# A change to a kernel

A Trainium2 kernel in Tile. Each change is traced through the code before it is run; then its result is given, and at the end why.

## The inputs

From the reference program:

~~~python
D_MODEL = 1024
BATCH = 1
SEQ = 512
DEPTH = 2
N_META = 16
N_A = DEPTH // 2
N_B = DEPTH - N_A
N_HEADS = 8
HEAD_DIM = D_MODEL // N_HEADS
D_FF = 2816
CONV_WIDTH = 3
BLOCK = 128
PAD = (-N_META) % BLOCK
LN_EPS = 1e-5
DEEPNORM_ALPHA = (2 * DEPTH) ** 0.25
DEEPNORM_BETA = (8 * DEPTH) ** -0.25
NEG_INF = -1e30
kernel_name = "yoco_shortconv_fox_macaron_deepnorm"
_drawn_inputs = setup_inputs
def setup_inputs(seed: int = 0) -> dict:
    key = jax.random.key(seed)
    ks = jax.random.split(key, 20)
    f32 = jnp.float32
    def nrm(k, shape, scale):
        return jax.random.normal(k, shape, f32) * scale
    d_s = D_MODEL ** -0.5
    f_s = D_FF ** -0.5
    x = nrm(ks[0], (BATCH, SEQ, D_MODEL), 1.0)
    meta = nrm(ks[1], (N_META, D_MODEL), 1.0)
    ffn1_wg = nrm(ks[2], (DEPTH, D_MODEL, D_FF), d_s)
    ffn1_wu = nrm(ks[3], (DEPTH, D_MODEL, D_FF), d_s)
    ffn1_wd = nrm(ks[4], (DEPTH, D_FF, D_MODEL), f_s * DEEPNORM_BETA)
    ffn2_wg = nrm(ks[5], (DEPTH, D_MODEL, D_FF), d_s)
    ffn2_wu = nrm(ks[6], (DEPTH, D_MODEL, D_FF), d_s)
    ffn2_wd = nrm(ks[7], (DEPTH, D_FF, D_MODEL), f_s * DEEPNORM_BETA)
    ln_gain = 1.0 + nrm(ks[8], (DEPTH, 3, D_MODEL), 0.02)
    ln_bias = nrm(ks[9], (DEPTH, 3, D_MODEL), 0.02)
    conv_w_in = nrm(ks[10], (N_A, D_MODEL, 3 * D_MODEL), d_s)
    conv_w = nrm(ks[11], (N_A, CONV_WIDTH, D_MODEL), CONV_WIDTH ** -0.5)
    conv_w_out = nrm(ks[12], (N_A, D_MODEL, D_MODEL), d_s * DEEPNORM_BETA)
    w_k = nrm(ks[13], (D_MODEL, D_MODEL), d_s)
    w_v = nrm(ks[14], (D_MODEL, D_MODEL), d_s * DEEPNORM_BETA)
    w_f = nrm(ks[15], (D_MODEL, N_HEADS), d_s * 0.5)
    kv_w = jnp.concatenate([w_k, w_v, w_f], axis=1)
    f_bias = 3.0 + nrm(ks[16], (N_HEADS,), 0.5)
    attn_w_q = nrm(ks[17], (N_B, D_MODEL, D_MODEL), d_s)
    attn_w_o = nrm(ks[18], (N_B, D_MODEL, D_MODEL), d_s * DEEPNORM_BETA)
    return {"x": x, "meta": meta,
            "ffn1_wg": ffn1_wg, "ffn1_wu": ffn1_wu, "ffn1_wd": ffn1_wd,
            "ffn2_wg": ffn2_wg, "ffn2_wu": ffn2_wu, "ffn2_wd": ffn2_wd,
            "ln_gain": ln_gain, "ln_bias": ln_bias,
            "conv_w_in": conv_w_in, "conv_w": conv_w, "conv_w_out": conv_w_out,
            "kv_w": kv_w, "f_bias": f_bias,
            "attn_w_q": attn_w_q, "attn_w_o": attn_w_o}
def setup_inputs(seed=0):
    import zlib
    import numpy as np
    out = dict(_drawn_inputs(seed))
    spreads = {}
    factors = {'meta': 10.935, 'f_bias': 26.624, 'attn_w_q': 2.986}
    for name, (base, spread) in spreads.items():
        noise = np.random.default_rng([zlib.crc32(name.encode()), seed]).standard_normal(out[name].shape)
        drawn = base * np.exp(spread * noise) if base else spread * noise
        out[name] = __import__('jax').numpy.asarray(drawn.astype(out[name].dtype))
    for name, factor in factors.items():
        out[name] = (out[name] * factor).astype(out[name].dtype)
    return out
~~~

## The kernel

This version passes the check below. Parts that the changes do not touch are left out, as marked.

~~~python
import math
from contextlib import ExitStack
import concourse.bass as bass
import concourse.tile as tile
from concourse import mybir
from concourse.masks import make_identity
from concourse._compat import with_exitstack
F32 = mybir.dt.float32
F32R = mybir.dt.float32r
I32 = mybir.dt.int32
AF = mybir.ActivationFunctionType
ALU = mybir.AluOpType
# ... lines 13 to 15 left out
P = 128
D = 1024
KD = D // P
S = 512
M = 16
T = S + M
FF = 2816
NF = FF // P
H = 8
DEPTH = 2
ALPHA = (2 * DEPTH) ** 0.25
# ... lines 27 to 35 stand in the diff
KH = KD // 2
@with_exitstack
def trunk_kernel(
    ctx: ExitStack,
    tc: tile.TileContext,
    x, meta,
    ffn1_wg, ffn1_wu, ffn1_wd, ffn2_wg, ffn2_wu, ffn2_wd,
    ln_gain, ln_bias, conv_w_in, conv_w, conv_w_out, kv_w, f_bias,
    attn_w_q, attn_w_o, out,
):
    nc = tc.nc
    cpool = ctx.enter_context(tc.tile_pool(name="cpool", bufs=1))
# ... lines 48 to 50 left out
    rawp = ctx.enter_context(tc.tile_pool(name="rawp", bufs=3))
    wp = ctx.enter_context(tc.tile_pool(name="wp", bufs=5))
    gup = ctx.enter_context(tc.tile_pool(name="gup", bufs=8))
    nrm = ctx.enter_context(tc.tile_pool(name="nrm", bufs=1))
    tiny = ctx.enter_context(tc.tile_pool(name="tiny", bufs=2))
    dram = ctx.enter_context(tc.tile_pool(name="dram", bufs=1, space=DRAM))
    psp = ctx.enter_context(tc.tile_pool(name="psp", bufs=8, space=PSUM))
    def psum(name):
        return psp.tile([P, 512], F32, tag="ps", name=name)
    def htile(name, dtype=F32R):
        return hid.tile([P, T], dtype, tag="h", name=name)
    def gtile(name, n=T, dtype=F32):
        return gup.tile([P, T + 2], dtype, tag="g", name=name)[:, :n]
    def xtile(name, dtype=F32R):
        return xp.tile([P, KH, HW], dtype, tag="x", name=name)
    ident = cpool.tile([P, P], F32, name="ident")
# ... lines 67 to 69 left out
    ones_all = cpool.tile([P, P], F32, name="ones_all")
# ... lines 71 to 77 left out
    vecs = cpool.tile([P, 120], F32, name="vecs")
    fbias = cpool.tile([H, 1], F32, name="fbias")
    cqT = cpool.tile([P, 4, H], F32, name="cqT")
    y = act.tile([P, KD, T], F32, name="y")
    k_dram = dram.tile([H, P, T], F32, name="k_dram")
    v_dram = dram.tile([H, P, 5 * P], F32, name="v_dram")
    c_dram = dram.tile([H, T], F32, name="c_dram")
# ... lines 85 to 94 stand in the diff
            a, b = (t[:, :n].rearrange("p (k n) -> p k n", k=shape[0]) for t in (wh, wl))
        nc.scalar.copy(a, src)
        nc.vector.tensor_tensor(b, src, a.bitcast(F32), ALU.subtract)
        return a, b
# ... lines 99 to 105 stand in the diff
                raw = rawp.tile([P, KD, 256], F32, tag="raw", name="raw")
                self.raw[g] = raw
                c = self.c0 + g * 256
                nc.sync.dma_start(
                    raw[:, :self.kn, :],
                    self.a[self.r0:self.r0 + self.kn * P, c:c + 256].rearrange("(k p) n -> p k n", p=P))
            return self.raw[g]
        def __call__(self, m):
            if m not in self.got:
                raw = self.load(m)
                g = m - m % 2
                if self.kn <= KH:
                    src = raw[:, :self.kn, :].rearrange("p k (j n) -> p j k n", j=2)
                    wh, wl = split_w(src, (2, self.kn, P))
                    for j in range(2):
# ... lines 121 to 131 stand in the diff
                raw = raw.rearrange("p (j k) n -> p j k n", j=2)
                self.raws[half] = raw
                for j, a in enumerate(self.aps):
                    nc.sync.dma_start(
                        raw[:, j], a[half * KH * P:(half + 1) * KH * P, :].rearrange(
                            "(k p) n -> p k n", p=P))
            return self.raws[half]
        def part(self, m, half):
            return self.load(half)[:, :, :, m * P:(m + 1) * P]
        def sums(self):
            if "s" in self.got:
                return
            s = wp.tile([P, KD * P], F32, tag="ws", bufs=1, name="s")
            s = s.rearrange("p (j k n) -> p j k n", j=2, k=KH)
            self.got["s"] = s
            a11, a21, a22 = self.part(0, 0), self.part(1, 0), self.part(1, 1)
            nc.vector.tensor_tensor(s, a21, a22, ALU.add)
            nc.vector.tensor_tensor(a21, a11, a21, ALU.add)
            nc.vector.tensor_tensor(a11, a11, s, ALU.add)
        def __call__(self, name):
            if name not in self.got:
                if name[0] == "s":
                    self.sums()
                if name == "s4":
# ... lines 156 to 165 stand in the diff
        waiting.append([n, fn])
    def tick():
        for entry in waiting:
            entry[0] -= 1
        due = [fn for n, fn in waiting if n <= 0]
        waiting[:] = [entry for entry in waiting if entry[0] > 0]
        for fn in due:
# ... lines 173 to 176 left out
    def gemms(jobs, ks, start=True, stop=True, chained=False):
        for k in ks:
            for ps, (wh, wl), (rh, rl) in jobs:
                for j, (a, b) in enumerate(((wl, rh), (wh, rl), (wh, rh))):
                    nc.tensor.matmul(
                        ps, lhsT=a[:, k, :], rhs=b(k),
                        start=start and k == ks[0] and j == 0,
                        stop=stop and k == ks[-1] and j == 2, skip_group_check=chained)
                tick()
    def run(units):
        gemms([job for jobs, _ in units for job in jobs], range(KD))
        for _, finish in units:
            finish()
    def split_x(dst_h, dst_l, src32):
        nc.scalar.copy(dst_h, src32)
        nc.vector.tensor_tensor(dst_l, src32, dst_h.bitcast(F32), ALU.subtract)
    class Plain:
        def __init__(self, layer):
            self.layer = layer
            self.q = {}
        def made(self, h, m):
            w = SPAN[self.layer][h][1]
            yv = cols(y, h, self.layer)
            key = (m // KH, h)
            if key not in self.q:
                self.q[key] = xtile("xh"), xtile("xl")
# ... lines 203 to 208 stand in the diff
                (lambda k, i=i: self.q[k // KH, h][i][:, k % KH, :w]) for i in range(2))
    class Mixed:
        def __init__(self, layer):
# ... lines 212 to 251 stand in the diff
        nc.vector.tensor_scalar(
            r.bitcast(I32), v.bitcast(I32), -0.5, 1597463007.0, ALU.mult, ALU.add)
        nc.vector.tensor_tensor(a, r, r, ALU.mult)
        nc.vector.scalar_tensor_tensor(a, a, -0.1875, v, ALU.mult, ALU.mult)
        nc.vector.scalar_tensor_tensor(r, a, 0.5625, r, ALU.add, ALU.mult)
        nc.vector.scalar_tensor_tensor(a, r, 64.0 / 9, r, ALU.mult, ALU.mult)
        nc.vector.tensor_tensor(v, v, a, ALU.mult)
        nc.vector.scalar_tensor_tensor(a, v, -10.0 / 3, v, ALU.add, ALU.mult)
        nc.vector.scalar_tensor_tensor(r, a, 5.0, r, ALU.add, ALU.mult)
# ... lines 261 to 267 stand in the diff
        def pre(self, h, scale):
            yv = cols(y, h, self.layer)
            w = yv.shape[2]
            first = nrm.tile([P, HW], F32R, tag="first", bufs=1, name="first")[:, :w]
            nc.scalar.copy(first, yv[:, 0, :])
            def shift():
                pc = psum("pc")[:, :w]
                nc.tensor.matmul(pc, lhsT=ones_pre, rhs=first, start=True, stop=True)
                if scale is None:
                    cb = pc.unsqueeze(1).broadcast_to([P, KD, w])
                    nc.vector.tensor_tensor(yv, yv, cb, ALU.subtract)
                else:
                    cb = pc.unsqueeze(1).broadcast_to([P, KD - 1, w])
                    nc.vector.tensor_tensor(yv[:, 0, :], yv[:, 0, :], pc, ALU.subtract)
                    nc.vector.scalar_tensor_tensor(
# ... lines 283 to 300 stand in the diff
        def post(self, h):
# ... lines 302 to 309 stand in the diff
            r, a = self.tmp(h, "r", 1), self.tmp(h, "a", 1)
            rsqrt(v, r, a)
# ... lines 312 to 318 stand in the diff
                for j in range(m, m + 2):
                    c = self.i * KD + j
                    nc.scalar.activation(
                        yv[:, j, :], yv[:, j, :], AF.Identity,
                        scale=vecs[:, c:c + 1], bias=vecs[:, 48 + c:49 + c])
                self.to.made(h, m)
    def lagged(n, head, layer, group=1, tail=0):
        seq = [[(m, h) for m in range(g, min(g + group, head))]
               for h in range(2) for g in range(0, head, group)]
# ... lines 328 to 333 stand in the diff
        else:
# ... lines 335 to 357 stand in the diff
        def __init__(self, quads, xs, outs):
            self.quads, self.xs, self.w = quads, xs, xs.w
            self.outs = outs
            self.t = {}
        def bank(self, name):
            self.t[name] = [psum(f"p{name}{j}")[:, :self.w] for j in range(2)]
        def product(self, bank, left, right, start):
            if start:
                self.bank(bank)
            wh, wl = self.quads(left)
            for j in range(2):
                gemms([(self.t[bank][j], (wh[:, j], wl[:, j]), self.xs[right])], range(KH),
                      start=start, chained=True)
        def out(self, j, m, h):
            if (j, m) not in self.t:
                self.t[j, m] = self.outs[j](m)
# ... lines 374 to 387 stand in the diff
            self.product("b", "s2", "t2", False)
            for j in range(2):
                nc.scalar.copy(self.out(j, 0, 1), self.t["b"][j])
        def p7(self):
            self.product("b", "s3", "t3", False)
# ... lines 393 to 419 stand in the diff
            finish(i, u)
            if after:
# ... lines 422 to 477 stand in the diff
    nc.gpsimd.dma_start(vr[96:120, :], conv_w[0].rearrange("j (m p) -> (j m) p", p=P))
# ... lines 479 to 506 stand in the diff
    def ztile(d, i, name):
        if i not in d:
            if i < 6:
                d[i] = htile(name)
            else:
                t = xtile(name).rearrange("p k c -> p (k c)")
                d[6], d[7] = t[:, :T], t[:, T:2 * T]
        return d[i]
    def conv_u(i, h):
        o, w = SPAN[0][h]
        pc, pv = (psum(n)[:, :w] for n in ("pcc", "pcv"))
        def finish():
            if h == 0:
                us[i] = gtile("us", T + 2)
                nc.gpsimd.memset(us[i][:, 0:2], 0.0)
            cs = gtile("cs", w)
            nc.scalar.copy(cs, pc)
            nc.vector.tensor_tensor(us[i][:, 2 + o:2 + o + w], cs, pv, ALU.mult)
        xo = xc.operands(h)
        return [(pc, w_in[1](i), xo), (pv, w_in[2](i), xo)], finish
    def conv_b(i, h):
        o, w = SPAN[0][h]
        pb = psum("pcb")[:, :w]
        def finish():
            u = us[i]
            tap = lambda j: vecs[:, 96 + j * KD + i:96 + j * KD + i + 1]
            z = gtile("z", w)
            nc.scalar.mul(z, u[:, o:o + w], tap(0))
            for j in (1, 2):
                nc.vector.scalar_tensor_tensor(
                    z, u[:, o + j:o + j + w], tap(j), z, ALU.mult, ALU.add)
            nc.vector.tensor_tensor(z, z, pb, ALU.mult)
            split_x(ztile(zh, i, "zh")[:, o:o + w], ztile(zl, i, "zl")[:, o:o + w], z)
        return [(pb, w_in[0](i), xc.operands(h))], finish
    for part, i, h in (
            (conv_u, 0, 0), (conv_u, 1, 0), (conv_b, 0, 0), (conv_u, 0, 1), (conv_b, 0, 1),
            (conv_u, 1, 1), (conv_b, 1, 0), (conv_b, 1, 1)):
# ... lines 544 to 553 left out
    xs2 = Mixed(0)
    ffn(0, ffn2_wg[0], ffn2_wu[0], ffn2_wd[0], 2, xs1, xs2)
    def turn_v(head, vT):
        vk, vm = gtile("vk", 4 * P), tiny.tile([M, P], F32, tag="vm", name="vm")
        pt = psum("pvt")
        for t in range(4):
            nc.tensor.transpose(
                out=pt[:, t * P:(t + 1) * P], in_=vT[:, t * P:(t + 1) * P], identity=ident)
        nc.vector.tensor_copy(vk, pt)
        pm = psum("pvm")
        nc.tensor.transpose(out=pm[:M, :P], in_=vT[:, 4 * P:T], identity=ident)
        nc.vector.tensor_copy(vm, pm[:M, :P])
        nc.gpsimd.dma_start(
# ... lines 567 to 579 stand in the diff
            return
        fr = tiny.tile([P, KD, H], F32, tag="fr", bufs=1, name="fr")
        nc.gpsimd.dma_start(fr, kv_w[:, 2 * D:2 * D + H].rearrange("(k p) n -> p k n", p=P))
        fh = wp.tile([P, KD * P], F32R, tag="wh", name="fh").rearrange("p (k n) -> p k n", k=KD)
        fl = wp.tile([P, KD * P], F32R, tag="wl", name="fl").rearrange("p (k n) -> p k n", k=KD)
        nc.gpsimd.memset(fh.bitcast(F32), 0.0)
        nc.gpsimd.memset(fl.bitcast(F32), 0.0)
        fn = wp.tile([P, KD * P], F32R, tag="wh", name="fn").rearrange("p (k n) -> p k n", k=KD)
        fm = wp.tile([P, KD * P], F32R, tag="wl", name="fm").rearrange("p (k n) -> p k n", k=KD)
        nc.gpsimd.memset(fn.bitcast(F32), 0.0)
        nc.gpsimd.memset(fm.bitcast(F32), 0.0)
        nc.vector.tensor_copy(fh[:, :, 0:H], fr)
        nc.vector.tensor_tensor(fl[:, :, 0:H], fr, fh[:, :, 0:H].bitcast(F32), ALU.subtract)
        nc.vector.tensor_scalar(fn[:, :, 0:H], fh[:, :, 0:H].bitcast(F32), -1.0, None, ALU.mult)
        nc.vector.tensor_scalar(fm[:, :, 0:H], fl[:, :, 0:H].bitcast(F32), -1.0, None, ALU.mult)
        z, e, q, q2, acc = (gtile(n)[:H] for n in ("z", "e", "q", "q2", "acc"))
# ... lines 596 to 603 stand in the diff
                gemms([(ps, wt, xs2[name])], range(KH), start=n == 0, stop=n == len(parts) - 1)
            nc.vector.tensor_scalar(z[:, o:o + w], ps[:H, :], fbias, None, ALU.add)
        nc.scalar.activation(e, z, AF.Abs)
        nc.scalar.activation(e, e, AF.Exp, scale=-1.0)
        nc.vector.tensor_scalar(q, e, 2.0, None, ALU.add)
        nc.vector.reciprocal(q, q)
# ... lines 610 to 612 left out
        for n in (15, 13, 11, 9, 7, 5, 3):
            nc.vector.scalar_tensor_tensor(acc, acc, 1.0 / n, q2, ALU.add, ALU.mult)
        nc.vector.scalar_tensor_tensor(acc, acc, 1.0, q, ALU.add, ALU.mult)
        nc.vector.tensor_scalar(z, z, 0.0, None, ALU.min)
        nc.vector.scalar_tensor_tensor(z, acc, -2.0, z, ALU.mult, ALU.add)
        nc.vector.memset(e, 1.0)
        nc.vector.tensor_tensor_scan(c_keep, e, z, 0.0, ALU.mult, ALU.add)
# ... lines 620 to 629 stand in the diff
            nc.tensor.transpose(
                out=pt[:, :H], in_=c_keep[:, M + t * P:M + (t + 1) * P], identity=ident[:H, :H])
# ... lines 632 to 638 stand in the diff
    qs, kts, vts, cks, ss, pTs, oh, ol = ({} for _ in range(8))
    def fetch(head):
        kts[head] = gtile("kt")
        nc.sync.dma_start(kts[head], k_dram[head])
        vt, v4 = gtile("vt", 4 * P), tiny.tile([M, P], F32, tag="v4", bufs=4, name="v4")
        vts[head] = vt, v4
# ... lines 645 to 650 left out
    def project(heads, parts):
        def unit(head, part):
            o, w = SPAN[1][part]
            ps = psum("pq")[:, :w]
            def finish():
                if part == 0:
                    qs[head] = htile("q", F32)
                nc.scalar.mul(qs[head][:, o:o + w], ps, QSCALE)
            return [(ps, q_w(head), xq.operands(part))], finish
        run([unit(head, part) for head in heads for part in parts])
    def scores(head):
# ... lines 662 to 665 left out
        for t in range(4):
            n = M + (t + 1) * P
            s = place[t]
            for a, b in ((0, n),) if n <= 512 else ((0, 272), (272, n)):
                ps = psum("psc")[:, :b - a]
                nc.tensor.matmul(
                    ps, lhsT=q[:, M + t * P:M + (t + 1) * P], rhs=kt[:, a:b],
# ... lines 673 to 711 left out
        if head not in d:
# ... lines 713 to 751 left out
    for head in range(3, 7):
# ... lines 753 to 773 left out
    def last(w, kn, operands):
# ... lines 775 to 778 left out
        for h in range(2):
            yv = cols(y, h, 1)
            pt = {}
# ... lines 782 to 792 left out
            def finish(h=h, pt=pt, st=st):
                mv = tiny.tile([P, 2, 2], F32, tag="mv", name="mv")
                for t in range(2):
                    nc.vector.bn_aggr(out=mv[:, t, :], in_=st[:, t, :, :])
                v, r, a = (tiny.tile([P, 2], F32, tag=n, name=n) for n in "vra")
                nc.vector.tensor_scalar(v, mv[:, :, 1], 4 * EPS, None, ALU.add)
                rsqrt(v, r, a)
                for t in range(2):
                    for g in range(2):
                        o = gtile("o", 512)
                        c = slice(g * 512, (g + 1) * 512)
                        nc.vector.scalar_tensor_tensor(
                            o, pt[t, g], mv[:, t, 0:1], gain[:, c], ALU.subtract, ALU.mult)
                        nc.vector.scalar_tensor_tensor(
# ... lines 807 to 815 stand in the diff
        flush()
    ffn(1, ffn2_wg[1], ffn2_wu[1], ffn2_wd[1], 5, xs3, None, last=last)
_INS = [
    "x", "meta", "ffn1_wg", "ffn1_wu", "ffn1_wd", "ffn2_wg", "ffn2_wu", "ffn2_wd",
    "ln_gain", "ln_bias", "conv_w_in", "conv_w", "conv_w_out", "kv_w", "f_bias",
    "attn_w_q", "attn_w_o",
]
_OUTS = [((1, 512, 1024), "float32")]
def kernel(**inputs):
# ... lines 825 to 831 left out
    for name in _INS:
        a = _np.ascontiguousarray(inputs[name])
        arrays[f"in_{name}_dram"] = a
        args.append(nc.dram_tensor(f"in_{name}_dram", a.shape, _mybir.dt.from_np(a.dtype), kind="ExternalInput").ap())
    for i, (shape, dtype) in enumerate(_OUTS):
        dt = _mybir.dt.from_np(_np.dtype(dtype))
        args.append(nc.dram_tensor(f"out_{i}_dram", shape, dt, kind="ExternalOutput").ap())
# ... lines 839 to 841 left out
    got = tuple(r.results[0][f"out_{i}_dram"] for i in range(len(_OUTS)))
    return got[0]
~~~

## The check

Each version is built for the chip and then run in the instruction-level simulator with its race detector on. The run must end, and the outputs must be finite and agree with the reference within bounds. A version can fail by a data race, a semaphore race, a deadlock, NaN or inf, wrong values, a read of memory that it has not written, or a refusal by the build. The simulator fills memory that was never written with NaN and refuses most reads of bytes that still belong to an earlier tile. Tile gives a tile its slot at its first write; tiles of one tag take their slots in the order in which the code first writes them, while other ready work may be reordered; a deadlock over slots is found when the kernel is built.

## Change 1, to the kernel above

~~~diff
--- before.py
+++ after.py
@@ -27,9 +27,10 @@
 EPS = 1e-5
 NEG = -1e30
 QSCALE = 1.0 / math.sqrt(P)
-CHUNKS = ((0, 6), (6, 6), (12, 6), (18, 4))
+CHUNKS = ((0, 4), (4, 6), (10, 6), (16, 6))
 LEAD = 3
-LAG = (6, 20)
+LAG = (5, 7)
+SOON = 600
 AHEAD = 3
 SPAN = (((0, 264), (264, 264)), ((16, 256), (272, 256), (16, 512)))
 HW = 264
@@ -85,10 +86,13 @@
     def cols(t, h, layer):
         o, w = SPAN[layer][h]
         return t[:, :, o:o + w]
-    def split_w(src, shape):
+    def split_w(src, shape, home=None):
         n = math.prod(shape)
-        wh = wp.tile([P, KD * P], F32R, tag="wh", name="wh")
-        wl = wp.tile([P, KD * P], F32R, tag="wl", name="wl")
+        if home:
+            wh, wl = (home(t).rearrange("p k c -> p (k c)")[:, :KD * P] for t in ("wh", "wl"))
+        else:
+            wh = wp.tile([P, KD * P], F32R, tag="wh", name="wh")
+            wl = wp.tile([P, KD * P], F32R, tag="wl", name="wl")
         if len(shape) == 3:
             a, b = (t[:, :n].rearrange("p (j k n) -> p j k n", j=shape[0], k=shape[1]) for t in (wh, wl))
         else:
@@ -99,7 +103,7 @@
     class Weights:
         def __init__(self, w_ap, r0, kn, c0, n):
             self.a, self.r0, self.kn, self.c0, self.n = w_ap, r0, kn, c0, n
-            self.raw, self.got = {}, {}
+            self.raw, self.got, self.home = {}, {}, {}
         def load(self, m):
             g = m // 2
             if g not in self.raw:
@@ -121,11 +125,11 @@
                         self.got[g + j] = wh[:, j], wl[:, j]
                 else:
                     self.got[m] = split_w(
-                        raw[:, :self.kn, (m - g) * P:(m - g + 1) * P], (self.kn, P))
+                        raw[:, :self.kn, (m - g) * P:(m - g + 1) * P], (self.kn, P), self.home.get(m))
             return self.got[m]
     class Quads:
         def __init__(self, aps):
-            self.aps, self.raws, self.got = aps, {}, {}
+            self.aps, self.raws, self.got, self.home = aps, {}, {}, {}
         def load(self, half):
             if half not in self.raws:
                 raw = rawp.tile([P, KD, 256], F32, tag="raw", name="raw")
@@ -156,10 +160,10 @@
                     a12 = self.part(0, 1)
                     nc.vector.tensor_tensor(a12, a12, self.part(0, 0), ALU.add)
                 src = {"a11": lambda: self.part(0, 0), "a12": lambda: self.part(0, 1),
-                       "a22": lambda: self.part(1, 1), "s1": lambda: self.got["s"],
+                       "a21": lambda: self.part(1, 0), "a22": lambda: self.part(1, 1), "s1": lambda: self.got["s"],
                        "s2": lambda: self.part(0, 0), "s3": lambda: self.part(1, 0),
                        "s4": lambda: self.part(0, 1)}[name]()
-                self.got[name] = split_w(src, (2, KH, P))
+                self.got[name] = split_w(src, (2, KH, P), self.home.get(name))
             return self.got[name]
     waiting = []
     def later(n, fn):
@@ -203,6 +207,8 @@
             a, b = self.q[key]
             k = m % KH
             split_x(a[:, k:k + 2, :w], b[:, k:k + 2, :w], yv[:, m:m + 2, :])
+        def sums(self):
+            pass
         def operands(self, h):
             w = SPAN[self.layer][h][1]
             return tuple(
@@ -212,40 +218,44 @@
             self.layer = layer
             self.w = SPAN[layer][0][1]
             self.q = {}
-            self.done = set()
         def tiles(self, name, k):
+            if name == "b12":
+                for t in ("xh", "xl"):
+                    self.q[name, t, k] = htile(t)[:, :2 * self.w].rearrange("p (k c) -> p k c", k=2)
+                return tuple(self.q[name, t, k] for t in ("xh", "xl"))
             if name not in self.q:
                 self.q[name] = xtile("xh"), xtile("xl")
             return tuple(t[:, k:k + 2, :self.w] for t in self.q[name])
+        def part(self, i, j, k):
+            return cols(y, j, self.layer)[:, i * KH + k:i * KH + k + 2, :]
         def made(self, h, m):
-            yv = [cols(y, i, self.layer) for i in range(2)]
-            b = lambda i, j: yv[j][:, i * KH + m % KH:i * KH + m % KH + 2, :]
-            k = m % KH
-            if h == 0 and m < KH:
-                a, c = self.tiles("n11", k)
-                nc.scalar.mul(a, b(0, 0), -1.0)
-                nc.vector.scalar_tensor_tensor(
-                    c, b(0, 0), -1.0, a.bitcast(F32), ALU.mult, ALU.subtract)
-            elif h == 0:
-                split_x(*self.tiles("b21", k), b(1, 0))
-            self.done.add((h, m))
-            if h == 0 or not {(1, k), (1, k + KH)} <= self.done:
-                return
+            i, k = m // KH, m % KH
+            split_x(*self.tiles(f"b{i + 1}{h + 1}", k), self.part(i, h, k))
+        def sums(self):
+            b = self.part
             w = self.w
-            sub = lambda t, p, q: nc.vector.tensor_tensor(t, p, q, ALU.subtract)
             new = lambda n: gtile(n, 2 * w).rearrange("p (k c) -> p k c", k=2)
-            t1, t3, t2 = new("t1"), new("t3"), new("t2")
-            sub(t1, b(0, 0), b(0, 1))
-            split_x(*self.tiles("t1", k), t1)
-            sub(t3, b(0, 1), b(1, 1))
-            sub(t2, b(0, 0), t3)
-            split_x(*self.tiles("t2", k), t2)
-            split_x(*self.tiles("t3", k), t3)
-            t4 = new("t4")
-            sub(t4, b(1, 0), t2)
-            split_x(*self.tiles("t4", k), t4)
-            split_x(*self.tiles("b22", k), b(1, 1))
+            t = {}
+            for k in range(0, KH, 2):
+                t1 = new("t1")
+                nc.vector.tensor_tensor(t1, b(0, 0, k), b(0, 1, k), ALU.subtract)
+                split_x(*self.tiles("t1", k), t1)
+            for k in range(0, KH, 2):
+                t3, t2 = new("t3"), new("t2")
+                nc.vector.tensor_tensor(t3, b(1, 1, k), b(0, 1, k), ALU.subtract)
+                nc.vector.scalar_tensor_tensor(t2, b(0, 0, k), -1.0, t3, ALU.mult, ALU.subtract)
+                split_x(*self.tiles("t2", k), t2)
+                t[k] = t2, t3
+            for k in range(0, KH, 2):
+                split_x(*self.tiles("t3", k), t[k][1])
+            for k in range(0, KH, 2):
+                t4, t2 = new("t4"), t[k][0]
+                nc.vector.scalar_tensor_tensor(t4, t2, -1.0, b(1, 0, k), ALU.mult, ALU.subtract)
+                split_x(*self.tiles("t4", k), t4)
         def __getitem__(self, name):
+            if name == "b12":
+                return tuple(
+                    (lambda k, t=t: self.q["b12", t, k - k % 2][:, k % 2, :]) for t in ("xh", "xl"))
             a, b = self.q[name]
             return (lambda k: a[:, k, :self.w]), (lambda k: b[:, k, :self.w])
     def rsqrt(v, r, a):
@@ -261,7 +271,7 @@
     class Norm:
         def __init__(self, layer, i, eps, to):
             self.layer, self.i, self.eps, self.to = layer, i, eps, to
-            self.s1, self.s2, self.early = {}, {}, {}
+            self.s1, self.s2, self.sq, self.early = {}, {}, {}, {}
         def tmp(self, h, tag, bufs=2):
             w = SPAN[self.layer][h][1]
             return nrm.tile([P, HW], F32, tag=tag, bufs=bufs, name=tag)[:, :w]
@@ -283,18 +293,22 @@
                         yv[:, 1:, :], yv[:, 1:, :], scale, cb, ALU.mult, ALU.subtract)
                 self.s2[h] = self.tmp(h, "s2")
                 nc.scalar.activation(self.s2[h], yv[:, 0, :], AF.Square)
-                for m in self.early.pop(h, ()):
-                    self.add(h, m)
+                for m, gather in self.early.pop(h, ()):
+                    self.add(h, m, gather)
             later(6, shift)
-        def add(self, h, m):
+        def add(self, h, m, gather):
             if h not in self.s2:
-                self.early.setdefault(h, []).append(m)
+                self.early.setdefault(h, []).append((m, gather))
                 return
+            gather()
             yv = cols(y, h, self.layer)
             if m == 1:
                 self.s1[h] = self.tmp(h, "s1")
-            sq = self.tmp(h, "sq", 2)
+            sq = self.tmp(h, "sq", 3)
             nc.scalar.activation(sq, yv[:, m, :], AF.Square)
+            if m == KD - 1:
+                self.sq[h] = sq
+                return
             nc.gpsimd.tensor_tensor(
                 self.s1[h], yv[:, 0, :] if m == 1 else self.s1[h], yv[:, m, :], ALU.add)
             nc.gpsimd.tensor_tensor(self.s2[h], self.s2[h], sq, ALU.add)
@@ -302,8 +316,16 @@
             yv = cols(y, h, self.layer)
             w = yv.shape[2]
             pd, pv = psum("pd")[:, :w], psum("pv")[:, :w]
-            nc.tensor.matmul(pd, lhsT=ones_all, rhs=self.s1[h], start=True, stop=True)
-            nc.tensor.matmul(pv, lhsT=ones_all, rhs=self.s2[h], start=True, stop=True)
+            for ps, parts in ((pd, (yv[:, KD - 1, :], self.s1[h])), (pv, (self.sq[h], self.s2[h]))):
+                for n, t in enumerate(parts):
+                    nc.tensor.matmul(ps, lhsT=ones_all, rhs=t, start=n == 0, stop=n == 1)
+            with tc.high_priority(offset=SOON):
+                self.finish(h, pd, pv)
+            if h == 1:
+                self.to.sums()
+        def finish(self, h, pd, pv):
+            yv = cols(y, h, self.layer)
+            w = yv.shape[2]
             v = self.tmp(h, "v", 1)
             nc.scalar.activation(v, pd, AF.Square)
             nc.vector.scalar_tensor_tensor(v, pv, self.eps, v, ALU.add, ALU.subtract)
@@ -312,7 +334,7 @@
             b = self.tmp(h, "b", 1)
             nc.vector.scalar_tensor_tensor(b, pd, -1.0, r, ALU.mult, ALU.mult)
             rb, bb = (t.unsqueeze(1).broadcast_to([P, 2, w]) for t in (r, b))
-            for m in (0, KH, 2, KH + 2):
+            for m in range(0, KD, 2):
                 ym = yv[:, m:m + 2, :]
                 nc.vector.tensor_tensor(ym, ym, rb, ALU.mult)
                 nc.vector.tensor_tensor(ym, ym, bb, ALU.add)
@@ -328,6 +350,26 @@
         for m in range(head, n):
             seq += [[(m, 0)], [(m, 1)]] if layer == 0 or m >= n - tail else [[(m, 2)]]
         return seq
+    def products(seq, w, kn, operands, opened, layer, first=3):
+        ks = list(range(kn - 2)) + [kn - 1, kn - 2]
+        pss = {}
+        def part(m, h, ks, start):
+            if start:
+                pss[m, h] = psum("pd_")[:, :SPAN[layer][h][1]]
+            gemms([(pss[m, h], w(m), operands(h))], ks, start=start, stop=ks[-1] == kn - 2)
+        if opened:
+            first = 0
+        for m, h in seq[:first]:
+            part(m, h, ks[:-1], True)
+        for n, (m, h) in enumerate(seq):
+            if (m, h) in opened:
+                pss[m, h] = opened[m, h]
+                gemms([(pss[m, h], w(m), operands(h))], [kn - 1], start=False)
+            elif n < first:
+                part(m, h, ks[-1:], False)
+            else:
+                part(m, h, ks, True)
+            yield (m, h), pss.pop((m, h))
     def down(layer, w, kn, operands, first, norm, scale, opened=None):
         if norm:
             seq = [(m, h) for g in (range(LEAD), range(LEAD, KD)) for h in range(2) for m in g]
@@ -335,23 +377,17 @@
             seq = [mh for g in lagged(KD, 0, layer) for mh in g]
         if opened:
             seq = [(0, 1), (0, 0), (1, 1)] + [mh for mh in seq if mh not in ((0, 1), (0, 0), (1, 1))]
-        for m, h in seq:
-            yv = cols(y, h, layer)
-            if opened and (m, h) in opened:
-                ps = opened[m, h]
-                gemms([(ps, w(m), operands(h))], [kn - 1], start=False)
+        for (m, h), ps in products(seq, w, kn, operands, opened or {}, layer):
+            ym = cols(y, h, layer)[:, m, :]
+            if norm and m > 0:
+                norm.add(h, m, lambda ym=ym, ps=ps: nc.vector.tensor_tensor(ym, ym, ps, ALU.add))
+            elif first:
+                nc.vector.scalar_tensor_tensor(ym, ym, scale, ps, ALU.mult, ALU.add)
             else:
-                ps = psum("pd_")[:, :yv.shape[2]]
-                gemms([(ps, w(m), operands(h))], range(kn))
-            if first and not (norm and m > 0):
-                nc.vector.scalar_tensor_tensor(yv[:, m, :], yv[:, m, :], scale, ps, ALU.mult, ALU.add)
-            else:
-                nc.vector.tensor_tensor(yv[:, m, :], yv[:, m, :], ps, ALU.add)
+                nc.vector.tensor_tensor(ym, ym, ps, ALU.add)
             if norm:
                 if m == 0:
                     norm.pre(h, scale if first else None)
-                else:
-                    norm.add(h, m)
                 if m == KD - 1:
                     later(LAG[h], lambda h=h: norm.post(h))
     class Unit:
@@ -374,14 +410,14 @@
             o, w = h * self.w, self.w
             return self.t[j, m][:, o:o + w]
         def p1(self):
-            self.product("b", "a11", "n11", True)
+            self.product("b", "a11", "b11", True)
             for j in range(2):
                 nc.scalar.copy(self.out(j, 0, 0), self.t["b"][j])
         def p2(self):
             self.product("a", "a12", "b21", True)
             for j in range(2):
                 o = self.out(j, 0, 0)
-                nc.vector.tensor_tensor(o, self.t["a"][j], o, ALU.subtract)
+                nc.vector.tensor_tensor(o, self.t["a"][j], o, ALU.add)
         def p5(self):
             self.product("c", "s1", "t1", True)
         def p6(self):
@@ -393,27 +429,44 @@
             for j in range(2):
                 o = self.out(j, 1, 1)
                 nc.scalar.copy(o, self.t["b"][j])
-                nc.vector.tensor_tensor(o, o, self.t["c"][j], ALU.subtract)
+                nc.vector.scalar_tensor_tensor(
+                    o, o, -1.0, self.t["c"][j], ALU.mult, ALU.subtract)
         def p4(self):
             self.product("b", "a22", "t4", False)
         def p3(self):
             self.product("c", "s4", "b22", False)
             for j in range(2):
                 o = self.out(j, 0, 1)
-                nc.vector.tensor_tensor(o, self.t["c"][j], o, ALU.subtract)
-    def run_units(units, finish, after=None):
-        units[0].p1()
-        units[0].p2()
-        for i, u in enumerate(units):
+                nc.vector.tensor_tensor(o, self.t["c"][j], o, ALU.add)
+    class Direct:
+        def __init__(self, quads, xs):
+            self.quads, self.xs, self.w = quads, xs, xs.w
+            quads.home = {"a11": xtile}
+        def half(self, h, finish):
+            ps = {(j, m): psum(f"pc{j}{m}")[:, :self.w] for m in range(2) for j in range(2)}
+            for n in range(2):
+                for m in range(2):
+                    wh, wl = self.quads(f"a{m + 1}{n + 1}")
+                    for j in range(2):
+                        gemms([(ps[j, m], (wh[:, j], wl[:, j]), self.xs[f"b{n + 1}{h + 1}"])],
+                              range(KH), start=n == 0, stop=n == 1, chained=True)
+            for m in range(2):
+                finish(m, h, ps[0, m], ps[1, m])
+    def run_units(units, finish, direct=None, after=None):
+        if direct:
+            for h in range(2):
+                units[0].half(h, direct)
+            if after:
+                after(0)
+        i0 = int(direct is not None)
+        units[i0].p1()
+        units[i0].p2()
+        for i, u in list(enumerate(units))[i0:]:
             nxt = units[i + 1] if i + 1 < len(units) else None
-            if i == 0 and nxt:
-                nxt.p1()
             u.p5()
             u.p6()
-            if i == 0 or not nxt:
-                u.p7()
-            else:
-                u.p7()
+            u.p7()
+            if nxt:
                 nxt.p1()
             u.p4()
             u.p3()
@@ -422,56 +475,68 @@
                 after(i)
             if nxt:
                 nxt.p2()
-    def ffn(layer, wg, wu, wd, ln, xs, to, last=None):
+    def ffn(layer, wg, wu, wd, ln, xs, to, last=None, ready=None, fresh=True):
         norm = Norm(layer, ln, 4 * EPS, to) if not last else None
         o0, w = SPAN[xs.layer][0][0], xs.w
         for c, (f0, fn) in enumerate(CHUNKS):
             hh, hl = {}, {}
-            def finish(i, u, hh=hh, hl=hl):
+            def split_h(j, a, src, hh=hh, hl=hl):
+                if j not in hh:
+                    hh[j], hl[j] = htile("hh"), htile("hl")
+                n = src.shape[1]
+                split_x(hh[j][:, o0 + a:o0 + a + n], hl[j][:, o0 + a:o0 + a + n], src)
+            def finish(i, u, split_h=split_h):
                 g = [u.t[0, m] for m in range(2)]
                 v = [u.t[1, m] for m in range(2)]
-                for m in (1, 0):
-                    j = 2 * i + m
-                    hh[j], hl[j] = htile("hh"), htile("hl")
-                    if m == 1:
-                        nc.scalar.activation(g[1][:, :w], u.t["b"][0], AF.Silu)
-                        nc.scalar.activation(g[1][:, w:2 * w], g[1][:, w:2 * w], AF.Silu)
-                        nc.vector.tensor_tensor(g[1][:, :w], g[1][:, :w], u.t["b"][1], ALU.mult)
-                        nc.vector.tensor_tensor(
-                            g[1][:, w:2 * w], g[1][:, w:2 * w], v[1][:, w:2 * w], ALU.mult)
-                    else:
-                        nc.scalar.activation(g[0][:, :2 * w], g[0][:, :2 * w], AF.Silu)
-                        nc.vector.tensor_tensor(
-                            g[0][:, :2 * w], g[0][:, :2 * w], v[0][:, :2 * w], ALU.mult)
-                    split_x(hh[j][:, o0:o0 + 2 * w], hl[j][:, o0:o0 + 2 * w], g[m][:, :2 * w])
+                nc.scalar.activation(g[1][:, :w], u.t["b"][0], AF.Silu, scale=-1.0)
+                nc.scalar.activation(g[1][:, w:2 * w], g[1][:, w:2 * w], AF.Silu)
+                nc.vector.scalar_tensor_tensor(
+                    g[1][:, :w], u.t["b"][1], -1.0, g[1][:, :w], ALU.mult, ALU.mult)
+                nc.vector.tensor_tensor(g[1][:, w:2 * w], g[1][:, w:2 * w], v[1][:, w:2 * w], ALU.mult)
+                split_h(2 * i + 1, 0, g[1][:, :2 * w])
+                nc.scalar.activation(g[0][:, :2 * w], g[0][:, :2 * w], AF.Silu)
+                nc.vector.tensor_tensor(g[0][:, :2 * w], g[0][:, :2 * w], v[0][:, :2 * w], ALU.mult)
+                split_h(2 * i, 0, g[0][:, :2 * w])
+            def direct(m, h, pg, pu, split_h=split_h):
+                sg = gtile("sg", w)
+                nc.scalar.activation(sg, pg, AF.Silu)
+                nc.vector.tensor_tensor(sg, sg, pu, ALU.mult)
+                split_h(m, h * w, sg)
             units = []
             for i in range(fn // 2):
                 c0 = (f0 + 2 * i) * P
-                units.append(Unit(
-                    Quads([a[:, c0:c0 + 256] for a in (wg, wu)]), xs,
-                    [lambda m: gtile("g"), lambda m: gtile("u")]))
-            run_units(units, finish)
+                q = ready if ready and not (c or i) else Quads([a[:, c0:c0 + 256] for a in (wg, wu)])
+                if c or i or not fresh:
+                    units.append(Unit(q, xs, [lambda m: gtile("g"), lambda m: gtile("u")]))
+                else:
+                    units.append(Direct(q, xs))
+            run_units(units, finish, direct if fresh and c == 0 else None)
             def operands(h, hh=hh, hl=hl):
                 o, w = SPAN[layer][h]
                 return (lambda k: hh[k][:, o:o + w]), (lambda k: hl[k][:, o:o + w])
             wts = Weights(wd, f0 * P, fn, 0, KD)
             if last and c == len(CHUNKS) - 1:
+                wts.home = {m: xtile for m in range(5, KD)}
                 last(wts, fn, operands)
                 return
             down(layer, wts, fn, operands, c == 0,
                  norm if c == len(CHUNKS) - 1 else None, 2 * ALPHA)
     ctx.enter_context(tc.manual_schedule(engines={mybir.EngineType.PE}))
     xs0 = Mixed(0)
+    first = Quads([a[0][:, :256] for a in (ffn1_wg, ffn1_wu)])
     half = D // 2
     rows = ((0, P), (P, 120), (248, P), (376, P), (504, 8))
     mt = [htile("mt", F32)[:M, :half] for _ in range(2)]
     for j in range(2):
         nc.sync.dma_start(mt[j], meta[:, j * half:(j + 1) * half])
     xt = []
-    for r0, n in rows:
+    for i, (r0, n) in enumerate(rows):
         xt.append([htile("xt", F32)[:n, :half] for _ in range(2)])
         for j in range(2):
             nc.sync.dma_start(xt[-1][j], x[0, r0:r0 + n, j * half:(j + 1) * half])
+        if i == 1:
+            first.load(0)
+    first.load(1)
     vr = gtile("vr", P)[:120]
     nc.gpsimd.dma_start(vr[0:48, :], ln_gain.rearrange("l i (m p) -> (l i m) p", p=P))
     nc.gpsimd.dma_start(vr[48:96, :], ln_bias.rearrange("l i (m p) -> (l i m) p", p=P))
@@ -479,28 +544,30 @@
     nc.gpsimd.dma_start(fbias, f_bias.unsqueeze(1))
     def turn_x(h):
         c0, w = SPAN[0][h]
-        for m0 in (0, KH, 2, KH + 2):
-            for m in (m0, m0 + 1):
-                ps = psum("pt")
-                parts = [(mt, M)] if h == 0 else []
-                parts += [(xt[i], rows[i][1]) for i in ((0, 1) if h == 0 else (2, 3, 4))]
-                o = 0
-                for src, n in parts:
-                    nc.tensor.transpose(
-                        out=ps[:, o:o + n], in_=src[m // KH][:, (m % KH) * P:(m % KH + 1) * P],
-                        identity=ident[:n, :n])
-                    o += n
-                nc.scalar.copy(y[:, m, c0:c0 + w], ps[:, :w])
-            xs0.made(h, m0)
+        for m in range(KD):
+            ps = psum("pt")
+            parts = [(mt, M)] if h == 0 else []
+            parts += [(xt[i], rows[i][1]) for i in ((0, 1) if h == 0 else (2, 3, 4))]
+            o = 0
+            for src, n in parts:
+                nc.tensor.transpose(
+                    out=ps[:, o:o + n], in_=src[m // KH][:, (m % KH) * P:(m % KH + 1) * P],
+                    identity=ident[:n, :n])
+                o += n
+            nc.scalar.copy(y[:, m, c0:c0 + w], ps[:, :w])
+            if m % 2:
+                xs0.made(h, m - 1)
+        if h == 1:
+            xs0.sums()
     def turn_vecs():
         ps = psum("pvec")
         nc.tensor.transpose(out=ps[:, :120], in_=vr, identity=ident[:120, :120])
         nc.vector.tensor_copy(vecs, ps[:, :120])
     turn_x(0)
-    turn_x(1)
+    later(KD, lambda: turn_x(1))
     later(8 * KD, turn_vecs)
     xc = Plain(0)
-    ffn(0, ffn1_wg[0], ffn1_wu[0], ffn1_wd[0], 0, xs0, xc)
+    ffn(0, ffn1_wg[0], ffn1_wu[0], ffn1_wd[0], 0, xs0, xc, ready=first)
     w_in = [Weights(conv_w_in[0], 0, KD, j * D, KD) for j in range(3)]
     zh, zl = {}, {}
     us = {}
@@ -567,13 +634,24 @@
             v_dram[head, :, 0:4 * P].rearrange("p (t d) -> p t d", d=P),
             vk.rearrange("p (t d) -> p t d", d=P))
         nc.gpsimd.dma_start(v_dram[head, 0:M, 4 * P:5 * P], vm)
+    def kv_store(i, m, kT, vT):
+        head = 2 * i + m
+        nc.gpsimd.dma_start(k_dram[head], kT)
+        later(KD, lambda: turn_v(head, vT))
     def kv_done(i, u):
         for j in range(2):
-            nc.scalar.copy(u.out(j, 1, 0), u.t["b"][j])
+            nc.scalar.mul(u.out(j, 1, 0), u.t["b"][j], -1.0)
         for m in range(2):
-            head = 2 * i + m
-            nc.gpsimd.dma_start(k_dram[head], u.t[0, m])
-            later(KD, lambda head=head, vT=u.t[1, m]: turn_v(head, vT))
+            kv_store(i, m, u.t[0, m], u.t[1, m])
+    kv0 = {}
+    def kv_direct(m, h, *pss):
+        o, w = SPAN[0][h]
+        for j, ps in enumerate(pss):
+            if h == 0:
+                kv0[j, m] = htile("kvT", F32)
+            nc.scalar.copy(kv0[j, m][:, o:o + w], ps)
+        if h == 1:
+            kv_store(0, m, kv0[0, m], kv0[1, m])
     c_keep = nrm.tile([H, T], F32, name="c_keep")
     def gates(i):
         if i != 1:
@@ -596,8 +674,8 @@
         low = lambda a, b: (a[:, :KH], b[:, :KH])
         high = lambda a, b: (a[:, KH:], b[:, KH:])
         for h, parts in enumerate((
-                ((low(fn, fm), "n11"), (high(fh, fl), "b21")),
-                ((low(fh, fl), "t3"), (low(fh, fl), "b22"), (high(fh, fl), "b22")))):
+                ((low(fh, fl), "b11"), (high(fh, fl), "b21")),
+                ((low(fn, fm), "t3"), (low(fh, fl), "b22"), (high(fh, fl), "b22")))):
             o, w = SPAN[0][h]
             ps = psum("pf")[:, :w]
             for n, (wt, name) in enumerate(parts):
@@ -620,10 +698,11 @@
         nc.gpsimd.dma_start(c_dram, c_keep)
     kv_units = []
     for i in range(H // 2):
+        q = Quads([kv_w[:, j * D + i * 256:j * D + (i + 1) * 256] for j in range(2)])
         kv_units.append(Unit(
-            Quads([kv_w[:, j * D + i * 256:j * D + (i + 1) * 256] for j in range(2)]), xs2,
-            [lambda m: htile("kT", F32), lambda m: htile("vT", F32)]))
-    run_units(kv_units, kv_done, gates)
+            q, xs2, [lambda m: htile("kT", F32), lambda m: htile("vT", F32)])
+            if i else Direct(q, xs2))
+    run_units(kv_units, kv_done, kv_direct, gates)
     def turn_c():
         for t in range(4):
             pt = psum("pct")
@@ -632,7 +711,7 @@
             nc.vector.tensor_copy(cqT[:, t, :], pt[:, :H])
     later(20 * KD, turn_c)
     xq = Plain(1)
-    ffn(1, ffn1_wg[1], ffn1_wu[1], ffn1_wd[1], 3, xs2, xq)
+    ffn(1, ffn1_wg[1], ffn1_wu[1], ffn1_wd[1], 3, xs2, xq, fresh=False)
     opened = {}
     o_w = Weights(attn_w_o[0], 0, KD, 0, KD)
     q_w = Weights(attn_w_q[0], 0, KD, 0, H)
@@ -807,9 +886,8 @@
                             o, o, r[:, t:t + 1], bias[:, c], ALU.mult, ALU.add)
                         r0 = (2 * h + t) * P
                         nc.sync.dma_start(out[0, r0:r0 + P, c], o)
-            for m in range(KD):
-                ps = psum("pd_")[:, :yv.shape[2]]
-                gemms([(ps, w(m), operands(h))], range(kn))
+            for (m, _), ps in products(
+                    [(m, h) for m in range(KD)], w, kn, operands, {}, 1, 0 if h else 3):
                 nc.vector.tensor_tensor(yv[:, m, :], yv[:, m, :], ps, ALU.add)
                 later(4 + kn * max(0, 3 - m) * h, lambda m=m, turn=turn: turn(m))
             later(KD // 2, finish)
~~~

### Trace

1. The hunks in order.
- Constants: `CHUNKS` is reordered with the 4-block chunk first, and `LAG` becomes (5, 7). `SOON` is new.
- `split_w` gains `home`, which places a split in tag "x". `Weights` and `Quads` pass it, and `Quads` adds "a21".
- `Mixed`: new operand set b11, b12 (tag "h"), b21, b22 and t1..t4, with signs changed. `sums()` is split from `made`, and `Plain` gets an empty one.
- `Norm`: `add` takes `gather`, "sq" has 3 buffers, and the m=7 term is summed on PE. `finish` runs under high priority.
- `products` generator, used in `down` and `last`.
- `Unit`: sign changes. `Direct` is a plain product for the first unit, and `run_units` is reordered.
- `ffn`, prologue, kv and gates are adapted.

2. Counts. 4+6+6+6 = 22 = `NF`; the starts 0, 4, 10, 16 agree, and `fn // 2` gives 2, 3, 3, 3 units.

3. Do the signs agree? `Quads` gives s1 = a21+a22, s3 = a11+a21, s2 = a11+s1, s4 = a12+s2.
- New right-hand sides: t1 = b11-b12, t3 = b22-b12, t2 = -b11-t3 and t4 = -t2-b21.
- After p1, p6 and p7, bank "b" holds a11b11 + s2t2 + s3t3. The a11b11 terms cancel against s2's -a11b11. With a11 t2 = -a11b11-a11t3, the a11t3 terms cancel too. What remains is s1t2 + a21t3 = -a21b11 + a22(-b11-b22+b12).
- Adding a22t4 = a22(b11+b22-b12-b21) leaves -(a21b11+a22b21) = -c21.
- `kv_done` multiplies by -1.0, `finish` uses `scale=-1.0` and an stt with -1.0. These agree.
- c22: `-o - c` = a21b11 + a22(b11+b22-b12) - (a21+a22)(b11-b12) = a21b12+a22b22. Correct.
- c12: a11b11 + s2t2 + s1t1 + s4b22. Here s2t2+s2b22 = s2(b12-b11), and s1(b11-b12) reduces this to a11(b12-b11). With a11b11 and a12b22 the result is a11b12+a12b22. Correct.
- c11 is now `a + o`. Correct.

4. Gates. The second half needs low·b12 + high·b22. With b12 = b22 - t3, the list gives `fn` (negative) on t3 and `fh` on b22 for low and high. The first uses b11, b21. It matches.

5. Who writes b12 before it is read? `made(1, m)` for m=0, 2 writes `q["b12", t, 0]` and `..., 2`. `__getitem__` reads key `k - k % 2` and row `k % 2`. The tile is [P, 528] and `2 * w` is at most 528, so it fits. `half(1)` looks it up after `half(0)`, which runs 8 calls of 4 ticks = 32 ticks. `turn_x(1)` comes at tick 8, and `post(1)` at 7 ticks after (7, 1). Both precede the lookup, and so the names exist.

6. Direct. The first unit's names are a11, a21 (n=0), then a12, a22, each against `b{n+1}{h+1}`. That is a_{m1}b_{1h}+a_{m2}b_{2h}. `Quads.sums` is never called on this object, so `part(0,0)` is still raw a11. Four banks open; `start=n == 0` starts each once. `split_h` fills columns 0..w-1 for h=0 and w..2w-1 for h=1 from `o0`; `operands` read only those.

7. PSUM slots. Eight banks: `half(0)` holds 4, and the deferred `turn_x(1)` cycles one at a time, each freed by a ScalarE copy that waits on its own transpose only. With `post(1)` inside `half(0)`: 4 + pd + pv = 6. No cycle.

8. Could weight slots lock? wp has 5 each for "wh" and "wl". `Direct` keeps four splits over both halves: a11 in "x", three in wp. `last` visits all 8 m for h=0 and again for h=1. With kn=6 a split holds one m, giving eight live pairs: m 0..4 in wp (5) and 5..7 in "x". Exactly 5, and the `Quads` splits before them have had their last PE reads. In normed `down`, the sequence keeps m 0..2 and then 3..7, five at most. It closes.

9. Tag "x". The pool's `bufs` is in a left-out line. Mixed takes 14 as before; a11's home adds 2 until its last read in `half(1)`. If slots are short, t4 is last in order, and PE does not need t4 until p4, after `half(1)`; nothing that `half(1)` needs comes behind it in "x". A wait, not a cycle. In `last`, xs3 is dead before the 6 home tiles.

10. Tag "h". Prologue: mt 2 + xt 10. b12 is first written after `turn_x(0)` releases mt and xt[0..1], which are 6 tiles. First chunk: 8 hh/hl + 4 b12 = 12, the same as a 6-block chunk. In a normed down, b12 is written only after `post(1)`, where all hh reads lie earlier in PE order.

11. `products`. ks = 0..kn-3, kn-1, kn-2. The first pass for three items takes `ks[:-1]`, and its last k is kn-1, so stop is False; then `[kn-2]` stops with start False. Each k is counted once. Opened items have `first = 0` and add only kn-1, as earlier. Three banks stay open, plus others within eight.

12. `gather`. (0,0) yields, and `pre` schedules `shift` 6 ticks on. (1,0) and (2,0) take one tick each, before `shift`. They are queued in `early` with their banks. Is y scaled before the add? `shift` scales `yv[:, 1:, :]` and then calls `add`, which gathers. Later items gather at once, since `s2[h]` is set. The deferral removes what would have been an unscaled add. The `ym=ym, ps=ps` defaults bind correctly. Banks: 2 waiting + (0,1) + pc = 4.

13. Norm sums. s1 holds 0..6 and s2 holds 0..6; PE adds y7 and `self.sq[h]`. "sq" m=7 is held until `post`, at most 5 or 7 ticks; two buffers remain for others. `yv[:, 7]` is rewritten in `finish`, after the matmul whose result it needs.

14. Operands. Each new stt has at most one PSUM input (the Trainium skill's PSUM page gives that limit for VectorE); GpSimd touches SBUF only. The home view has 4·264 = 1056 columns, above the 1024 taken. F32R is kept.

15. SBUF. Growth is one [P, 264] fp32 buffer, 1056 bytes; the total cannot be formed from the printed lines.

16. `first.load` puts two raw tiles in a 3-slot pool; the `ready` object is the one Direct reads. `kv0` is written in both halves, 264 + 264 = 528 columns, before `kv_store`.

17. Weighing. No fault follows from the printed lines. The riskiest new access is `half(1)` reading b12 and the a11 home tile in borrowed slots; the tick order (8 or 7 against 32) and the late place of t4 close it. What remains is slot pressure in pools whose sizes are not printed, and the high-priority reordering, which tracked dependencies should keep safe. A pass is expected; a slot deadlock or lack of space would be the next likeliest.

Verdict before the run: it passes the check (chance of passing: 77 in 100).

### Result

The version passed the check. It also gave the right result on a Trainium2 chip.

## Why change 1 passed

A near version deadlocked:

~~~text
DeadlockException: Deadlock detected!
Tile wh_21002 (needed by I-21004, InstTensorCopy from kernel.py::100) is waiting for a slot of tag 'wh' (without tag= or offset=, a tile's tag is its name) of pool 'wp' (bufs=5); all of that tag's slots are held by wh_20866, wh_20886, wh_20908, wh_20940, wh_20974.
If the tiles on a line above must be live at the same time, raise bufs= for their tag or give some of them another tag.
  line 915, in kernel: with _tile.TileContext(nc) as tc:
~~~

From that version to this one (the hunks that bear on the fault; 2 others are left out):

~~~diff
--- before.py
+++ after.py
@@ -104,5 +104,5 @@
         def __init__(self, w_ap, r0, kn, c0, n):
             self.a, self.r0, self.kn, self.c0, self.n = w_ap, r0, kn, c0, n
-            self.raw, self.got = {}, {}
+            self.raw, self.got, self.home = {}, {}, {}
         def load(self, m):
             g = m // 2
@@ -126,5 +126,5 @@
                 else:
                     self.got[m] = split_w(
-                        raw[:, :self.kn, (m - g) * P:(m - g + 1) * P], (self.kn, P))
+                        raw[:, :self.kn, (m - g) * P:(m - g + 1) * P], (self.kn, P), self.home.get(m))
             return self.got[m]
     class Quads:
@@ -516,4 +517,5 @@
             wts = Weights(wd, f0 * P, fn, 0, KD)
             if last and c == len(CHUNKS) - 1:
+                wts.home = {m: xtile for m in range(5, KD)}
                 last(wts, fn, operands)
                 return
~~~

The tightest place is the last down projection. There `CHUNKS` ends with `(16, 6)`, so `kn` is 6, above `KH` = 4, and each `m` takes its own split. The loops in `last` go over all eight `m` for `h` = 0 and again for `h` = 1, and `self.got` keeps every split for the second use. Eight "wh" tiles would be live in a pool with `bufs=5`.

`wts.home = {m: xtile for m in range(5, KD)}` sends m = 5, 6, 7 to tag "x", through `self.home.get(m)`. Five remain in "wh". In the parent kernel the last chunk was `(18, 4)`: `kn` = 4 takes the branch with two `m` per split, four tiles in all.

The near version lacks that line. Its message names tag 'wh', five holders, and a sixth tile needed by a copy: the tile that `nc.scalar.copy(a, src)` writes, likely m = 5's; the message does not name the `m`. PE order is fixed by `manual_schedule`, and the first five splits have their last reads in the second pass, after m = 5.

The rule comes from the message and the code: tiles of one tag live together may not exceed its `bufs`.

The two versions also differ in 2 hunks that are not printed here; the near version's build stopped, so it gives no values.

The trace in hindsight. Step 8 decided it: "eight live pairs: m 0..4 in wp (5) and 5..7 in "x"". The near version's message bears it out as far as it goes: five "wh" tiles held and a sixth waiting.

Step 6 is right in "`Quads.sums` is never called on this object": for kv the statement holds, and for the first FFN unit too, since `Direct` asks only for a11, a21, a12, a22; so it stands. Step 7's "4 + pd + pv = 6" omits nothing printed.

Step 12 rightly saw that `gather` keeps a deferred add behind the scaling in `shift`.

Step 9 rested on the left-out `bufs` of "x", and step 15 on sums not printed; the pass settles both.

To carry over. When a chunk reordering changes the size of the last chunk, recount how many weight splits stay live across a loop that visits them twice, against the tag's `bufs`.
